# A change to a kernel

A Trainium2 kernel in Tile. Each change is traced through the code before it is run; then its result is given, and at the end why.

## The inputs

From the reference program:

~~~python
D_MODEL = 1024
BATCH = 1
SEQ = 1024
DEPTH = 2
DEC_BATCH = 8
DEC_SEQ = 16
PAST_LEN = 1024
CHUNK = 64
N_A = DEPTH // 2
N_B = DEPTH - N_A
N_MEM = 256
DA_HEADS = 4
DA_QK = 64
DA_V = 2 * DA_QK
DA_W = DA_HEADS * DA_V
SW_HEADS = 8
SW_KV = 2
SW_GROUP = SW_HEADS // SW_KV
SW_HD = 64
SW_W = SW_HEADS * SW_HD
WINDOW = 128
MEM_HEADS = 4
MEM_HD = 128
MEM_W = MEM_HEADS * MEM_HD
MIX_W = DA_W + MEM_W
A_SIZES = (DA_HEADS * 2 * DA_QK, DA_HEADS * 2 * DA_QK, DA_W, DA_W, MEM_W, MEM_W)
B_SIZES = (SW_W, SW_W, MEM_W, MEM_W)
ROPE_THETA = 500000.0
ROT_FRAC = 4
Q_BLOCK = 128
DN_ALPHA = (2 * DEPTH) ** 0.25
DN_BETA = (8 * DEPTH) ** -0.25
LN_EPS = 1e-5
NEG = -1e30
kernel_name = "yoco_diffattn_swa_sink_stream_step"
_drawn_inputs = setup_inputs
def setup_inputs(seed: int = 0) -> dict:
    key = jax.random.key(seed)
    ks = jax.random.split(key, 24)
    def nrm(k, shape, scale=1.0):
        return jax.random.normal(k, shape, jnp.float32) * scale
    wr = min(WINDOW, PAST_LEN)
    return {
        "x_prompt": nrm(ks[0], (BATCH, SEQ, D_MODEL)),
        "x_sample": nrm(ks[1], (DEC_BATCH, DEC_SEQ, D_MODEL)),
        "mem_prompt": nrm(ks[2], (BATCH, N_MEM, D_MODEL)),
        "cache_diff_k": nrm(ks[3], (N_A, DEC_BATCH, PAST_LEN, DA_HEADS, 2, DA_QK)),
        "cache_diff_v": nrm(ks[4], (N_A, DEC_BATCH, PAST_LEN, DA_HEADS, DA_V)),
        "cache_swa_k": nrm(ks[5], (DEC_BATCH, wr, SW_KV, SW_HD)),
        "cache_swa_v": nrm(ks[6], (DEC_BATCH, wr, SW_KV, SW_HD)),
        "cache_mem_k": nrm(ks[7], (DEPTH, DEC_BATCH, N_MEM, MEM_HEADS, MEM_HD)),
        "cache_mem_v": nrm(ks[8], (DEPTH, DEC_BATCH, N_MEM, MEM_HEADS, MEM_HD)),
        "w_in_a": nrm(ks[9], (N_A, D_MODEL, sum(A_SIZES)), D_MODEL ** -0.5),
        "lam_q1": nrm(ks[10], (N_A, DA_QK), 0.1),
        "lam_k1": nrm(ks[11], (N_A, DA_QK), 0.1),
        "lam_q2": nrm(ks[12], (N_A, DA_QK), 0.1),
        "lam_k2": nrm(ks[13], (N_A, DA_QK), 0.1),
        "diff_norm_g": 1.0 + nrm(ks[14], (N_A, DA_V), 0.02),
        "w_in_b": nrm(ks[15], (N_B, D_MODEL, sum(B_SIZES)), D_MODEL ** -0.5),
        "sinks": nrm(ks[16], (N_B, SW_HEADS), 0.5),
        "w_kv_shared": nrm(ks[17], (D_MODEL, 2 * SW_KV * SW_HD), D_MODEL ** -0.5),
        "w_mem_kv": nrm(ks[18], (DEPTH, D_MODEL, 2 * MEM_W), D_MODEL ** -0.5),
        "w_out": nrm(ks[19], (DEPTH, MIX_W, D_MODEL), MIX_W ** -0.5 * DN_BETA),
        "ln_g": 1.0 + nrm(ks[20], (DEPTH, D_MODEL), 0.02),
        "ln_b": nrm(ks[21], (DEPTH, D_MODEL), 0.02),
    }
def setup_inputs(seed=0):
    import zlib
    import numpy as np
    out = dict(_drawn_inputs(seed))
    spreads = {}
    factors = {'cache_mem_k': 3.276,
     'lam_q1': 200.0,
     'lam_k1': 2.707,
     'lam_q2': 54.448,
     'lam_k2': 8.695,
     'diff_norm_g': 95.085,
     'sinks': 64.0}
    for name, (base, spread) in spreads.items():
        noise = np.random.default_rng([zlib.crc32(name.encode()), seed]).standard_normal(out[name].shape)
        drawn = base * np.exp(spread * noise) if base else spread * noise
        out[name] = __import__('jax').numpy.asarray(drawn.astype(out[name].dtype))
    for name, factor in factors.items():
        out[name] = (out[name] * factor).astype(out[name].dtype)
    return out
~~~

## The kernel

This version passes the check below. Parts that the changes do not touch are left out, as marked.

~~~python
import collections
import math
import numpy as np
import concourse.bass as bass
import concourse.tile as tile
from concourse import mybir
from concourse._compat import with_exitstack
F32 = mybir.dt.float32
F32R = mybir.dt.float32r
AF = mybir.ActivationFunctionType
ALU = mybir.AluOpType
AX = mybir.AxisListType
PSUM = bass.MemoryType.PSUM
D = 1024
NK = 8
NT = 9
NPT = 8
DB = 8
NEG = -float(2.0 ** 100)
TOP = float(np.finfo(np.float32).max)
ALPHA = 4 ** 0.25
EPS = 1e-5
LAM_INIT = 0.8 - 0.6 * math.exp(-0.3 * 0)
MEM_SCALE = 128 ** -0.5
QK_SCALE = 0.125
LAG = 3
TIE = False
PROMPT = 4000
ORDER = [
[('gA', 0), ('kvA', 1), ('gA', 1), ('M', 0, 0), ('mq0', 1), ('M', 0, 1), ('mq0', 0), ('mq0', 2), ('mq0', 3), ('M', 1, 0), ('M', 1, 1), ('mg0', 0), ('mg0', 1), ('mg0', 2), ('mg0', 3)], [('gs', 0), ('gs', 1), ('mq1', 0), ('mq1', 1), ('mq1', 2), ('gs', 2), ('gs', 3), ('mg1', 0), ('mq1', 3), ('mg1', 3), ('mg1', 1), ('mg1', 2)]]
HEADS = [1, 2]
URGENT = 4000
RAWS = {"wraw": 3, "draw": 4, "ev": 2}
RATES = {('A', 0): (1.0, 3.5, 4), ('A', 1): (0.8, 1.76, 4), ('m', 0): (1.6, 3.25, 7), ('B', 0): (2.17, 2.16, 5), ('B', 1): (0.9, 3.0, 4), ('m', 1): (1.32, 2.18, 5)}
DECODE = 1.76
DECODE_FIRST = (8, 0, 1, 2, 3, 4, 5, 6, 7)
START = 0.8
POOLS = 5
BUILD = 2.53
class Side:
    def __init__(self, gen, done):
        self.gen, self.done, self.need, self.due = gen, done, None, 0.0
    def advance(self, n):
        self.due += n
        while self.due >= 1:
            self.due -= 1
            if self.need is None or self.need in self.done:
                self.need = next(self.gen, None)
    def flush(self):
        for _ in self.gen:
            pass
class Kernel:
    def __init__(self, ctx, tc, d):
        self.tc, self.nc, self.d = tc, tc.nc, d
        pool = lambda name, bufs, **kw: ctx.enter_context(tc.tile_pool(name=name, bufs=bufs, **kw))
        self.one = pool("one", 1)
        self.two = pool("two", 2)
        self.wpool = pool("wpool", 8)
        self.dram = pool("dram", 1, space=bass.MemoryType.DRAM)
        self.psum = pool("psum", 2, space=PSUM)
        self.uid, self.tiles = 0, {}
        self.fillers, self.done = collections.deque(), set()
        self.plan, self.loaded = [], {}
        self.recent, self.last = collections.deque(maxlen=LAG), None
        self.urgent = self.held = False
        self.rate = self.credit = 0.0
        self.turns = 0
        self.count, self.key, self.wz = 0, None, {}
    def nm(self, s):
        self.uid += 1
        return f"{s}_{self.uid}"
    def take(self, pool, shape, dt, tag, bufs):
        x = pool.tile(shape, dt, tag=tag, name=self.nm(tag), bufs=bufs)
        self.tiles[x.tensor.name] = tag, bufs, pool is self.psum
        return x
    def t1(self, shape, tag, dt=F32):
        return self.take(self.one, shape, dt, tag, 1)
    def t2(self, shape, tag, dt=F32, bufs=None):
        bufs = bufs or 2
        return self.take(self.two, shape, dt, tag, bufs)
    def ps(self, tag):
        bufs = {"pj": 2, "sc": 2, "tp": 2, "dc": 1, "do": 1}[tag]
        return self.take(self.psum, [128, 512], F32, tag, bufs)
    def split(self, hi, lo, src, eh="act", el="dve"):
        nc = self.nc
        if eh == "act":
            nc.scalar.copy(hi, src)
        else:
            nc.vector.tensor_copy(hi, src)
        (nc.vector if el == "dve" else nc.gpsimd).tensor_tensor(lo, src, hi, op=ALU.subtract)
    def load(self, tag, src):
        raw = self.t2([128, 512], tag, bufs=RAWS[tag])[:, :math.prod(src.shape[1:])]
        if len(src.shape) == 3:
            raw = raw.rearrange("p (a b) -> p a b", b=src.shape[2])
        self.nc.sync.dma_start(raw, src)
        return raw
    def load_split(self, hi, lo, tag, src, eh="act", el="dve"):
        self.split(hi, lo, self.load(tag, src), eh, el)
    def mm(self, *args, **kw):
        self.last = self.nc.tensor.matmul(*args, **kw).ins.name
    def tr(self, out, in_):
        k = in_.shape[0]
        self.last = self.nc.tensor.transpose(out, in_, self.ident[:k, :k]).ins.name
    def mm3(self, out, lh, ll, rh, rl, start=True, stop=True):
        self.mm(out, lh, rh, start=start, stop=False)
        self.mm(out, lh, rl, start=False, stop=False)
        self.mm(out, ll, rh, start=False, stop=stop)
    def background(self, name, gen):
        self.fillers.append((name, gen))
    def step(self):
        while self.fillers:
            if next(self.fillers[0][1], self) is not self:
                return True
            self.done.add(self.fillers.popleft()[0])
        return False
    def dose(self):
        if not self.urgent:
            self.recent.append(self.last)
        self.credit += DECODE if self.urgent else self.rate
        if not self.urgent and not self.held:
            self.steps()
    def steps(self):
        while self.credit >= 1:
            self.credit -= 1
            self.step()
    def first(self, gen, offset):
        while True:
            self.urgent = True
            with self.tc.high_priority(offset=offset):
                x = next(gen, self)
            self.urgent = False
            self.steps()
            if x is self:
                return
            yield x
    def need(self, name):
        while name not in self.done:
            self.step()
    def finish(self, *names):
        while self.fillers and not (names and all(x in self.done for x in names)):
            self.step()
    def fmm(self, *args, **kw):
        ins = self.nc.tensor.matmul(*args, **kw).ins
        if self.recent and TIE:
            order = mybir.DependencyInfo(mybir.DependencyClass.NoSync, mybir.DependencyReason.DATA)
            self.tc.add_manual_dep(ins, self.recent[0], order, reason="background")
    def phase(self, key):
        if self.key != key:
            self.key = key
            if key:
                self.rate, self.dec_rate, self.depth = RATES[key]
    def pipe(self, units, dec, builds):
        live, units = [], iter(units)
        while True:
            new = []
            if len(live) < self.depth:
                new = [f() for f in [next(units, None)] if f]
            if not live and not new:
                return
            self.count += len(new)
            self.held = True
            old, live = live, []
            for g in new + old:
                with self.tc.high_priority(offset=PROMPT):
                    on = next(g, self) is not self
                if on:
                    live.append(g)
                self.steps()
            self.held = False
            new = [g for g in live if g in new]
            live = live[len(new):] + live[:len(new)]
            dec.advance(self.dec_rate)
            builds.advance(BUILD)
    def since(self, n):
        while self.count < n:
            yield
    def side(self, gen):
        return Side(gen, self.done)
# ... lines 179 to 191 left out
    def setup(self):
# ... lines 193 to 230 left out
        self.mix = [[self.dram.tile([128, 512], F32, name=f"mix{l}_{t}") for t in range(NT)] for l in range(2)]
        self.q = [self.dram.tile([512, NT * 128], F32, name=f"q{l}") for l in range(2)]
        self.od = [self.dram.tile([128, 256], F32, name=f"od{p}") for p in range(2)]
        self.om = [self.dram.tile([128, 512], F32, name=f"om{l}") for l in range(2)]
        self.mixm = [[self.dram.tile([128, 4, 256], F32, name=f"mixm{l}_{pr}") for pr in range(4)] for l in range(2)]
        self.x1 = [self.dram.tile([128, 1024], F32, name=f"x1_{t}") for t in range(NT)]
        self.pre = {}
        kv = ((("kvA", 0), 256), (("kvA", 1), 256), (("kvB", 0), 128))
        self.kT = {k: self.dram.tile([n, NT * 128], F32, name=f"kT_{k[0]}_{k[1]}") for k, n in kv}
        self.v = {k: self.dram.tile([128, NT, n], F32, name=f"v_{k[0]}_{k[1]}") for k, n in kv}
    def load_x(self):
        self.TT = [self.t1([128, NK, NT * 128], x, F32R) for x in ("th", "tl")]
        self.T = [[x[:, :, t * 128:(t + 1) * 128] for x in self.TT] for t in range(NT)]
        for t in DECODE_FIRST:
            th, tl = self.T[t]
            for c in range(2):
                k = slice(4 * c, 4 * c + 4)
                raw = self.t2([128, 4, 128], "P0" if c else "kh", bufs=3 - c)
                self.nc.sync.dma_start(raw, self.d["xT"][t][:, k, :])
                self.split(th[:, k, :], tl[:, k, :], raw, "act", "dve")
    def weights(self, key, n=NK):
        while len(self.loaded.get(key, ((),))[0]) < n:
            self.preload(1)
        return self.loaded.pop(key)
    def planned(self, key, src):
        per = 512 // src.shape[2]
        self.plan += [(key, src[:, k:k + per, :]) for k in range(0, src.shape[1], per)]
    def preload(self, n, el="pool"):
        for key, src in self.plan[:n]:
            h, lo = (self.take(self.wpool, [128, 512], F32R, x, 8) for x in ("wh", "wl"))
            c = src.shape[2]
            view = lambda x: x.rearrange("p (a b) -> p a b", b=c)
            self.load_split(view(h), view(lo), "wraw", src, "act", el)
            w = self.loaded.setdefault(key, ([], []))
            for x, y in ((h, w[0]), (lo, w[1])):
                y += [x[:, j * c:(j + 1) * c] for j in range(src.shape[1])]
        del self.plan[:n]
    def product_T(self, w, tok):
        acc = self.ps("pj")[:, 0:384]
        for k in range(NK):
            self.fmm(acc, w[0][k], self.TT[0][:, k, tok], start=(k == 0), stop=False)
            self.fmm(acc, w[0][k], self.TT[1][:, k, tok], start=False, stop=False)
            self.fmm(acc, w[1][k], self.TT[0][:, k, tok], start=False, stop=(k == NK - 1))
            if k < NK - 1:
                yield
        return acc
# ... lines 277 to 321 left out
    def load_q(self, l, pair, t):
        self.need((("q", l), t // 3))
        x = self.t2([128, 256], "ldq").rearrange("p (a b) -> p a b", b=128)
        src = self.q[l][pair * 128:(pair + 1) * 128, t * 128:(t + 1) * 128].rearrange("(c d) t -> d c t", d=64)
        for i in range(2):
            self.nc.sync.dma_start(x[64 * i:64 * i + 64], src)
        qh, ql = self.q_tiles()
        self.split(qh, ql, x, "act", "pool")
        return [(qh[:, c], ql[:, c]) for c in range(2)]
    def load_q8(self, l, j):
        x = self.t2([128, 256], "ldq8", bufs=1).rearrange("p (a b) -> p a b", b=128)
        src = self.q[l][j * 256:(j + 1) * 256, NPT * 128:].rearrange("(h r) t -> r h t", r=128)
        self.nc.sync.dma_start(x, src)
        return x
    def reload_T(self, key, tag, tok, bufs=2, n=1):
        w = tok.stop - tok.start
        x = self.t2([128, 256], tag, bufs=bufs)[:, :n * w].rearrange("p (a b) -> p a b", b=w)
        for i in range(n):
            self.nc.sync.dma_start(x[:, i, :], self.pre[(*key[:-1], key[-1] + i), "T"][:, tok])
        return x
    def proj(self, t, w, n=512):
        th, tl = self.T[t]
        acc = self.ps("pj")
        mm = self.fmm
        for k in range(NK):
            mm(acc[:, :n], th[:, k, :], w[0][k], start=(k == 0), stop=False)
            mm(acc[:, :n], th[:, k, :], w[1][k], start=False, stop=False)
            mm(acc[:, :n], tl[:, k, :], w[0][k], start=False, stop=(k == NK - 1))
            if k < NK - 1:
                yield
        return acc
    def rope(self, x, t, n):
        nc = self.nc
        r = x[:, :, 0:16]
        tb = self.t2([128, n, 16], "ropeb", bufs=1)
        c = self.rc[:, t, :].unsqueeze(1).unsqueeze(1).broadcast_to([128, n, 2, 8])
        s0 = self.rs[:, t, 0:8].unsqueeze(1).broadcast_to([128, n, 8])
        s1 = self.rs[:, t, 8:16].unsqueeze(1).broadcast_to([128, n, 8])
        nc.gpsimd.tensor_tensor(tb[:, :, 0:8], x[:, :, 8:16], s0, op=ALU.mult)
        nc.gpsimd.tensor_tensor(tb[:, :, 8:16], x[:, :, 0:8], s1, op=ALU.mult)
        r4 = r.rearrange("p a (c b) -> p a c b", b=8)
        nc.gpsimd.tensor_tensor(r4, r4, c, op=ALU.mult)
        nc.gpsimd.tensor_tensor(r, r, tb, op=ALU.add)
    def gate(self, u, g):
        self.nc.scalar.activation(u, g, AF.Tanh, scale=0.5)
        self.nc.vector.scalar_tensor_tensor(u, u, 1.0, g, op0=ALU.add, op1=ALU.mult)
    def scratch(self, key, t, n):
        return self.pre.setdefault((key, t), self.dram.tile([128, n], F32, name=f"pre_{key[0]}_{key[1]}_{t}"))
    def load_k(self, key, rows, tok, x):
        w = tok.stop - tok.start
        for i in range(2):
            self.nc.sync.dma_start(x[64 * i:64 * i + 64, :w], self.kT[key][rows, tok])
        return x[:, :w]
    def load_v(self, key, t, n, cols, x):
        w = cols.stop - cols.start
        x = x[:, :n * w].rearrange("p (a b) -> p a b", b=w)
        self.nc.sync.dma_start(x, self.v[key][:, t:t + n, cols])
        return x
    def reload_cols(self, key, t, u):
        y = self.t2([128, 256], "ldu")[:, :u.stop - u.start]
        self.nc.sync.dma_start(y, self.pre[key, t][:, u])
        return y
    def evac(self, ev, acc, t, n):
        self.nc.scalar.copy(ev[:, :n * 64], acc[:, :n * 64])
        self.rope(ev[:, :n * 64].rearrange("p (a b) -> p a b", b=64), t, n)
        return n * 64
# ... lines 388 to 416 left out
    def load_k8(self, key, n):
        x = self.t2([128, 256], "ldq8", bufs=1)[:, :n * 128].rearrange("p (a b) -> p a b", b=128)
        self.nc.sync.dma_start(x, self.kT[key][:, NPT * 128:].rearrange("(h r) t -> r h t", r=128))
        return x
    def store_T(self, dst, src):
        n = src.shape[1]
        x = self.t2([128, 256], "mraw")[:, :n]
        self.nc.vector.transpose(x, src)
        for i in range(4):
            rows = slice(32 * i, 32 * i + 32)
            self.nc.sync.dma_start(dst.rearrange("(j c) t -> c j t", c=32)[:, :, rows], x[rows].rearrange("c (j r) -> c j r", r=32))
    def q_tiles(self):
        return [self.t2([128, 2, 128], x, F32R, bufs=2) for x in ("qh", "ql")]
    def stack_k(self, dst, x):
        self.nc.scalar.copy(dst, x)
        self.nc.gpsimd.tensor_tensor(dst[64:128], x[64:128], dst[64:128], op=ALU.subtract)
    def diff_prompt(self, p, h, t, built):
# ... lines 434 to 441 left out
        for c in range(2):
            nh = (n + 511) // 512
            scs = []
            m2 = self.t2([128, 2], "m2", bufs=3)
            for i in range(nh):
                kn = min(512, n - 512 * i)
# ... lines 448 to 452 left out
                if i == nh - 1:
                    nc.vector.memset(sc[0:64, kn - 64:kn], NEG)
                nc.vector.tensor_reduce(m2[:, i:i + 1], sc[:, :kn], axis=AX.X, op=ALU.max, negate=True)
                scs.append((sc, kn))
            nmx = m2[:, 0:1]
            if nh == 2:
                nc.vector.tensor_tensor(nmx, nmx, m2[:, 1:2], op=ALU.min)
            pt = self.t2([128, 1024], f"P{c}", bufs=2 - c)
            st = self.t2([128, 2], f"s{c}", bufs=2)
            for i, (sc, kn) in enumerate(scs):
                nc.scalar.activation(pt[:, 512 * i:512 * i + kn], sc[:, :kn], AF.Exp, bias=nmx, accum_out=st[:, i:i + 1])
            if nh == 2:
                nc.vector.tensor_tensor(st[:, 0:1], st[:, 0:1], st[:, 1:2], op=ALU.add)
            P.append(pt)
            s.append(st[:, 0:1])
        yield
        r1 = self.t2([128, 1], "r1", bufs=2)
# ... lines 470 to 474 left out
        A = P[0]
# ... lines 476 to 495 left out
    def split_T(self, blocks):
        n = len(blocks)
        tp = self.ps("tp").rearrange("p (a b) -> p a b", b=128)
        for j, x in enumerate(blocks):
            self.tr(tp[:, j, :], x)
        self.dose()
        ah = self.t2([128, 4, 128], "ah", F32R)
        al = self.t2([128, 4, 128], "al", F32R)
        self.split(ah[:, :n], al[:, :n], tp[:, :n], "act", "dve")
        return ah[:, :n], al[:, :n]
    def head_rms(self, out, o, gu, junk, x=""):
        nc = self.nc
        ss = self.t2([128, 2], "ss" + x, bufs=2)
        nc.vector.tensor_scalar(junk, o, -(2.0 ** 65), 2.0 ** 65, op0=ALU.max, op1=ALU.min)
        nc.scalar.activation(junk, junk, AF.Square, scale=2.0 ** -34, accum_out=ss[:, 0:1])
        rr = self.t2([128, 1], "rr" + x, bufs=2)
        nc.vector.tensor_scalar(rr, ss[:, 0:1], 2.0 ** 60, 2.0 ** 61, op0=ALU.min, op1=ALU.mult)
        nc.vector.tensor_scalar(rr, rr, EPS, None, op0=ALU.add)
        nc.gpsimd.tensor_tensor(rr, rr, self.nhalf[:, 0:1], op=ALU.pow)
        nc.vector.tensor_scalar(ss[:, 1:2], ss[:, 0:1], 2.0 ** 60, None, op0=ALU.is_lt)
        nc.vector.tensor_tensor(rr, rr, ss[:, 1:2], op=ALU.mult)
        nc.vector.scalar_tensor_tensor(out, o, rr, gu, op0=ALU.mult, op1=ALU.mult)
    def qbd_tile(self):
        x = self.t1([128, 512], "qbd", F32R)
        self.nc.gpsimd.memset(x.bitcast(F32), 0.0)
        return x
    def blocks(self, x, off, sb, sh):
        x = x[:, off:off + 16]
        return bass.AP(x.tensor, x.offset, [x.ap[0], [sb, 2], [sh, 2], [1, 16]])
    def add_parts(self, out, o, x, nm):
        self.nc.vector.tensor_tensor_reduce(out, o, x, -1.0, TOP, ALU.add, ALU.min, nm)
    def dk_tiles(self, n=512):
        return [self.t2([128, 512], x, F32R, bufs=4)[:, :n] for x in ("dkh", "dkl")]
    def p_tile(self, dt=F32):
        return self.t2([128, 512], "dP", dt, bufs=3)
    def raw_split(self, src, eh="act", el="dve"):
        h, lo = self.dk_tiles()
        self.turns += 1
        self.load_split(h, lo, "draw", src, eh, "pool" if self.turns % POOLS == 0 else el)
        return h, lo
    def diff_dec_units(self, p):
        c = {}
        return ([lambda bp=bp: self.diff_dec_s(p, bp, c) for bp in range(4)],
                [lambda bp=bp: self.diff_dec_v(p, bp, c) for bp in range(4)])
    def diff_dec_s(self, p, bp, c):
# ... lines 541 to 562 left out
        P = [None, None]
# ... lines 564 to 570 left out
        nc.vector.tensor_reduce(sn[:, 64:80], sn[:, 0:64].rearrange("p (x k) -> p k x", k=16), axis=AX.X, op=ALU.add)
        nc.vector.tensor_reduce(nm[:, 2:3], sn[:, 64:80], axis=AX.X, op=ALU.max, negate=True)
        nc.scalar.activation(Pn[:, 0:16], sn[:, 64:80], AF.Exp, bias=nm[:, 2:3], accum_out=st[:, 2:3])
        yield
# ... lines 575 to 600 left out
        for b in range(2):
            r = [slice(64 * b + 32 * i, 64 * b + 32 * i + 32) for i in range(2)]
            for i in range(2):
                x, w = P[i], nm[:, 4 + i:5 + i]
                at, of = r[i], r[1 - i]
                nc.scalar.activation(y[at], x[of], AF.Copy, scale=w[of])
                nc.vector.scalar_tensor_tensor(P[0][at], x[at], w[at], y[at], op0=ALU.mult, op1=ALU.add)
            w = nm[:, 6:7]
            nc.scalar.activation(z[r[0]], Pn[r[1], 0:16], AF.Copy, scale=w[r[1]])
# ... lines 610 to 613 left out
    def diff_dec_v(self, p, bp, c):
        nc = self.nc
        P = c[bp]
        at = self.ps("dc")
        av = at.rearrange("p (f j b x) -> p j b f x", f=2, b=2, x=32)
        for j in range(4):
            self.tr(av[:, j], P[:, j * 128:(j + 1) * 128])
        self.dose()
        aT = [self.p_tile(F32R).rearrange("p (a y x) -> p a y x", y=2, x=64) for _ in range(2)]
        for i, x in enumerate(aT):
            self.split(x[:, :, 0, :], x[:, :, 1, :], at[:, i * 256:(i + 1) * 256].rearrange("p (a x) -> p a x", x=64), "act", "dve")
        atn = self.ps("dc")
        self.tr(atn[0:48, 0:128], self.Pn)
# ... lines 627 to 658 left out
    def pick(self, dst, o, b0):
        ob = self.t2([128, 512], "ob", bufs=1)[0:64]
        self.nc.scalar.copy(ob, o[64:128])
        self.nc.vector.tensor_tensor(ob, o[0:64], ob, op=ALU.add)
        for x in range(4):
            b = b0 + x // 2
            src = ob[x * 16:x * 16 + 16, x * 128:(x + 1) * 128]
            self.nc.sync.dma_start(dst[b * 16:b * 16 + 16, (x % 2) * 128:(x % 2) * 128 + 128], src)
    def new_v(self, key, b0, nb, n):
        raw = self.t2([128, 512], "draw", bufs=RAWS["draw"])[0:16]
        src = self.v[key][:, NPT].rearrange("(b q) c -> q b c", q=16)[:, b0:b0 + nb, :]
        self.nc.sync.dma_start(raw[:, 0:nb * n].rearrange("q (b c) -> q b c", c=n), src)
        self.split(self.vn[0:16], self.vn[32:48], raw, "dve", "dve")
    def layer_a_kv(self, p):
        d = self.d
        rows = lambda t: slice(t * 128, (t + 1) * 128)
        cols = slice(p * 256, (p + 1) * 256)
        return self.project_kv(("kvA", p), 4,
                        lambda t, k: self.nc.sync.dma_start(d["kd"][rows(t), cols], k),
                        lambda t, v: self.nc.sync.dma_start(d["vd"][rows(t), cols], v), DECODE_FIRST)
    def kv_tile(self, tag, shape):
        return self.t2(shape, tag, F32R, bufs=3)
# ... lines 681 to 717 left out
    def project_mem(self, l, part):
        nc, d, out = self.nc, self.d, ("mk", "mv")[part]
        acc = [self.ps("pj") for _ in range(2)]
        for k in range(NK):
# ... lines 722 to 725 left out
            for j in range(2):
# ... lines 727 to 729 left out
                self.fmm(acc[j], ml, wh, start=False, stop=(k == NK - 1))
                if j == 0 or k < NK - 1:
                    yield
            self.preload(2)
# ... lines 734 to 739 left out
    def load_mem(self, name, l):
        x = self.t2([128, 1024], "P0")
        for i in range(2):
            self.nc.sync.dma_start(x[:, i * 512:i * 512 + 512], self.pre[(name, l), i])
        return x[:, 0:512], x[:, 512:1024]
    def build_mem(self, l, n0, n1):
        mk, mv = [], []
        def fill():
# ... lines 748 to 750 left out
            for i, raw in enumerate(self.load_mem("mk", l)):
                tp = self.ps("tp").rearrange("p (a b) -> p a b", b=128)
                for j in range(4):
                    self.tr(tp[:, j, :], raw[:, j * 128:(j + 1) * 128])
                at = lambda x: x[:, :, i * 128:(i + 1) * 128]
                self.split(at(mk[0]), at(mk[1]), tp)
                yield
            yield from self.since(n1)
# ... lines 759 to 763 left out
    def mem_prompt(self, l, h, pr, built):
# ... lines 765 to 772 left out
        yield
        while not mk:
            build.advance(1)
        sc = self.ps("sc")
# ... lines 777 to 779 left out
        nmx = self.t2([128, 4], "nmx4", bufs=2)[:, 0:2]
        nc.vector.tensor_reduce(nmx, sc[:, 0:512].rearrange("p (a b) -> p a b", b=256), axis=AX.X, op=ALU.max, negate=True)
        P = self.t2([128, 1024], "P0")
        s = self.t2([128, 4], "s4", bufs=2)[:, 0:2]
# ... lines 784 to 803 left out
    def mem_dec_units(self, l):
        c = {}
        ids = [(p, bq) for p in range(2) for bq in range(2)]
        return ([lambda p=p, bq=bq: self.mem_dec_s(l, p, bq, c) for p, bq in ids],
                [lambda p=p, bq=bq: self.mem_dec_v(l, p, bq, c) for p, bq in ids])
    def mem_dec_s(self, l, p, bq, c):
# ... lines 810 to 839 left out
        P = self.p_tile()
# ... lines 841 to 852 left out
    def mem_dec_v(self, l, p, bq, c):
        nc, d = self.nc, self.d
        P = c[p, bq]
# ... lines 856 to 872 left out
    def mem_units(self, l, built):
        pairs = range(4) if l else range(3, -1, -1)
        unit = lambda h, pr: lambda: self.mem_prompt(l, h, pr, built)
        turn = lambda pr: [lambda t=t: self.turn(l, t) for t in (2 * pr, 2 * pr + 1)] + [lambda: self.out_units(l, pr)]
        first = HEADS[l]
        units = [unit(h, pr) for h in range(first) for pr in pairs]
        last = [(pr, unit(h, pr)) for pr in pairs for h in range(first, 4)]
        n = 4 - first
        units += [u for _, u in last[:n]]
        for i, pr in enumerate(pairs):
            units += [u for _, u in last[n * i + n:n * i + n + 1]] + [lambda: iter([0, 0])] * (2 * (i == 3)) + turn(pr) + [u for _, u in last[n * i + n + 1:n * i + 2 * n]]
        return units
    def out_units(self, l, pr):
        for _ in range(3):
            yield
        for t in (2 * pr, 2 * pr + 1):
            self.background(("z", l, t), self.out_first(l, t))
# ... lines 890 to 908 left out
    def layer_end(self, l, dec):
        dec.flush()
        self.turn_new(l)
        self.background(("z", l, NPT), self.out_first(l, NPT))
        self.finish()
    def norm_stats(self, zz):
        nc = self.nc
        st = self.t2([128, 2, 6], "bn")
        for i in range(2):
            nc.vector.bn_stats(st[:, i, :], zz[i])
        mv = self.t2([128, 2], "bna")
        nc.vector.bn_aggr(mv, st)
        rr = self.t2([128, 1], "lnr")
        nc.vector.tensor_scalar(rr, mv[:, 1:2], EPS, None, op0=ALU.add)
        nc.gpsimd.tensor_tensor(rr, rr, self.nhalf[:, 0:1], op=ALU.pow)
        return mv, rr
# ... lines 925 to 944 left out
    def layer_b_kv(self):
        nc, d = self.nc, self.d
        def put(name):
            def f(t, x):
                if t >= 7:
                    nc.sync.dma_start(d[name][t - 7], x)
            return f
        return self.project_kv(("kvB", 0), 2, put("swk"), put("swv"), range(NT))
    def layer_b_build(self):
        K = [self.kv_tile("kh", [128, 1024]) for _ in range(2)]
        V = [self.kv_tile("vh", [128, 8, 128]) for _ in range(2)]
# ... lines 956 to 966 left out
    def layer_b(self, K, V, dec):
        self.phase(None)
        built = self.build_mem(1, 16, 19)
        units = [lambda j=j, t=t: self.swa_prompt(j, t, K, V) for j in range(2) for t in range(NPT)]
        self.count = 0
        self.pipe(units + self.mem_units(1, built), dec, built[2])
        self.layer_end(1, dec)
    def swa_prompt(self, j, t, K, V):
# ... lines 975 to 983 left out
        P = self.t2([128, 4, 256], "P0")
        s = self.t2([128, 4], "s4", bufs=2)
        for x2 in range(2):
# ... lines 987 to 996 left out
            xs = slice(2 * x2, 2 * x2 + 2)
            nc.vector.tensor_reduce(nmx[:, xs], sv[:, :, :n], axis=AX.X, op=ALU.max, negate=True)
            nc.vector.tensor_tensor(nmx[:, xs], nmx[:, xs], ns[:, xs], op=ALU.min)
            for xx in range(2):
# ... lines 1001 to 1015 left out
        for kv in range(2):
            for kb in range(nb):
                for i in range(2):
                    x = a[kb][i][:, 2 * kv:2 * kv + 2]
                    self.mm(o[:, kv], V[kv][:, k0 // 128 + kb], x, start=(kb + i == 0), stop=(kb == nb - 1 and i == 1))
            self.dose()
        yield
# ... lines 1023 to 1029 left out
    def swa_dec_units(self):
        c = {}
        return ([lambda b=b: self.swa_dec_s(b, c) for b in range(DB)], [lambda b=b: self.swa_dec_v(b, c) for b in range(DB)])
    def swa_dec_s(self, b, c):
# ... lines 1034 to 1066 left out
        nmx = self.t2([128, 1], "nmx", bufs=2)
        nc.vector.tensor_reduce(nmx, sc[:, 0:144], axis=AX.X, op=ALU.max, negate=True)
        nc.vector.tensor_tensor(nmx, nmx, self.nsinkr, op=ALU.min)
        P = c[b] = self.p_tile()
# ... lines 1071 to 1119 left out
    def to_T(self, t, *halves):
        th, tl = self.T[t]
        for c in range(2):
            tp = self.ps("tp").rearrange("p (a b) -> p a b", b=128)
            for j in range(4):
                self.tr(tp[:, j, :], halves[c][:, j * 128:(j + 1) * 128])
            self.split(th[:, 4 * c:4 * c + 4, :], tl[:, 4 * c:4 * c + 4, :], tp, "act", "dve")
    def x_rows(self, l, t, g):
        src = self.d["xn"][t] if l == 0 else self.x1[t]
        xr = self.t2([128, 512], "ev", bufs=RAWS["ev"])
        self.nc.sync.dma_start(xr, src[:, g * 512:(g + 1) * 512])
        return xr
    def out_first(self, l, t):
        if l not in self.wz:
            self.wz[l] = self.weights(("O", l, 0))
        if t == NPT:
            self.preload(8)
        acc = yield from self.proj(t, self.wz[l])
        xr = self.x_rows(l, t, 0)
        self.nc.vector.scalar_tensor_tensor(xr, xr, ALPHA, acc, op0=ALU.mult, op1=ALU.add)
        self.nc.sync.dma_start(self.scratch(("z", l), t, 512), xr)
        yield
# ... lines 1142 to 1168 left out
    def filler(self, *key):
        if key[0] == "M":
            return self.project_mem(*key[1:])
        if key[0] == "kvA":
            return self.layer_a_kv(key[1])
        if key[0] == "gA":
            return self.project_gate(key)
        if key[0] == "gs":
            return self.project_T(key, order=(0, 1, 2))
        return self.project_T(key, MEM_SCALE if key[0][1] == "q" else None)
    def run(self):
        d = self.d
        src = {("kvB", 0): d["wKV"]}
        for j in range(4):
            src["gs", j] = d["wBT"][j]
        for l in range(2):
            src["kvA", l], src["gA", l] = d["wA"][l], d["wGA"][l]
            for i in range(2):
                src["M", l, i], src["O", l, i] = d["wM"][l, i], d["wO"][l, i]
            for j in range(4):
                src["q", l, j] = d["wQT"][l, j]
                for i, x in enumerate("qg"):
                    src[f"m{x}{l}", j] = (d["wBT"][4:12] if l else d["wAT"])[2 * j + i]
        plan = []
        for l in range(2):
            plan += [("kvB", 0) if l else ("kvA", 0)] + [("q", l, j) for j in range(4)] + ORDER[l] + [("O", l, g) for g in range(2)]
        plan = [(key, src[key]) for key in plan]
        for key, src in plan:
            if key[0] == "M":
                for k in range(0, NK, 2):
                    self.planned(("MT", *key[1:], k), d["memT"][:, k:k + 2, :])
                    self.planned((*key, k), src[:, k:k + 2, :])
            else:
                self.planned(key, src)
        for k in range(NK):
            self.preload(1, ("pool", "dve")[k % 2])
        self.load_x()
        self.setup()
        self.background(("kvA", 0), self.layer_a_kv(0))
        self.background(("q", 0), self.project_q(0, (2, 0, 1)))
        for key in ORDER[0]:
            self.background(key, self.filler(*key))
        self.finish(("kvA", 0))
        units = [self.diff_dec_units(0), self.diff_dec_units(1), self.mem_dec_units(0)]
        dec = self.side(self.weave(*[[u for g in units for u in g[i]] for i in range(2)]))
        self.layer_a(dec)
        def store(dst, z):
            for c in range(2):
                cols = slice(c * 512, (c + 1) * 512)
                self.nc.sync.dma_start(dst[:, cols], z[:, cols])
        def turn(t, z):
            store(self.x1[t], z)
            self.to_T(t, z[:, 0:512], z[:, 512:1024])
        self.background(("O", 0, 1), self.out_second(0, turn))
        d = self.d
        self.nc.sync.dma_start(d["swko"], d["csk_n"][:, 16:128, :])
        self.nc.sync.dma_start(d["swvo"], d["csv_n"][:, 16:128, :])
        self.background(("kvB", 0), self.layer_b_kv())
        self.finish()
        self.background(("q", 1), self.project_q(1, (0, 1, 2)))
        for key in ORDER[1]:
            self.background(key, self.filler(*key))
        self.phase(("B", 0))
        self.credit, self.rate = 0.0, 8.0
        K, V = self.layer_b_build()
        self.need((("q", 1), 0))
        units = [self.swa_dec_units(), self.mem_dec_units(1)]
        dec = self.side(self.weave(*[[u for g in units for u in g[i]] for i in range(2)]))
        self.layer_b(K, V, dec)
        self.background(("O", 1, 1), self.out_second(1, lambda t, z: store(d["y"][t], z)))
        self.finish()
class Order:
    ENGINES = ("PE", "DVE", "Activation", "Pool", "SP")
    HANDOVER = {("Activation", "Pool"): 77, ("DVE", "Pool"): 79, ("PE", "Pool"): 68, ("Activation", "PE"): 54, ("DVE", "PE"): 55,
                ("Pool", "PE"): 54}
    LANDING, RATE, ISSUE, WAKE = 2000.0, 15.5, 460.0, 70.0
    STEP = {"DVE": (1.06, 145), "Activation": (0.83, 170), "Pool": (2.16, 190)}
    AHEAD = {"DVE": 80, "Activation": 100, "Pool": 45}
    def __init__(self, tc, tiles, ident):
        self.tc, self.tiles, self.ident = tc, tiles, ident
        self.ins = [i for i in tc.nc.all_instructions() if self.traced(i)]
        self.engine = [self.ENGINES.index(str(i.engine).split(".")[-1]) for i in self.ins]
        self.depend()
        self.cost()
        self.slots()
    def traced(self, i):
        return i.bass_priority is not None and i.outs and hasattr(list(i.outs)[0], "bass_ap")
    def regions(self, a):
        t, ap, off = a.bass_ap.tensor, [list(x) for x in a.bass_ap.ap], a.bass_ap.offset
        key = (t.name, off, str(ap))
        if key in self.seen:
            return self.seen[key]
        tag = self.tiles.get(t.name)
        parts, size = 1, math.prod(t.shape)
        if tag:
            size = math.prod(t.shape[1:])
            (step, n), ap = ap[0], ap[1:]
            p, off = divmod(off, size)
            last = p + (n - 1) * (step // size)
            parts = sum(1 << x for x in range(p // 16, last // 16 + 1))
        if tag and tag[2]:
            parts, mask = 255, 1
        else:
            grain = 1 if size <= 512 else 16
            dims = sorted((x for x in ap if x[1] > 1), reverse=True)
            run = 1
            while dims and dims[-1][0] == run:
                run *= dims.pop()[1]
            starts = [off]
            for s, n in dims:
                starts = [x + s * k for x in starts for k in range(n)]
            mask = 0
            for x in starts:
                lo, hi = x // grain, (x + run - 1) // grain
                mask |= ((1 << (hi - lo + 1)) - 1) << lo
        self.seen[key] = t.name, parts, mask
        return self.seen[key]
    def depend(self):
        self.seen, past = {}, collections.defaultdict(list)
        self.pred, self.uses = [], []
        for i, ins in enumerate(self.ins):
            pred, names = set(), set()
            ops = [(w, self.regions(a)) for w, x in ((0, ins.ins), (1, ins.outs)) for a in x if hasattr(a, "bass_ap")]
            for w, (name, p, m) in ops:
                names.add(name)
                pred.update(j for j, w2, p2, m2 in past[name] if j != i and (w or w2) and p & p2 and m & m2)
                past[name].append((i, w, p, m))
            for w, (name, p, m) in ops:
                if w:
                    past[name] = [x for x in past[name] if x[0] == i or x[2] & ~p or x[3] & ~m]
            self.pred.append(pred)
            self.uses.append([x for x in names if x in self.tiles])
        self.succ = [[] for _ in self.ins]
        for i, pred in enumerate(self.pred):
            for j in pred:
                self.succ[j].append(i)
    def cost(self):
        self.hold, self.time, self.move = [], [], []
        size = lambda a: math.prod(n for _, n in list(a.bass_ap.ap)[1:])
        for i, e in zip(self.ins, self.engine):
            ops = [a for a in (*i.ins, *i.outs) if hasattr(a, "bass_ap")]
            out, name, move = list(i.outs)[0], self.ENGINES[e], None
            n = max(size(a) for a in ops)
            if name == "PE":
                h = 108.0 if any(a.bass_ap.tensor.name == self.ident for a in ops) else max(108.0, size(out) / 2.25 + 2.5)
                t = h + 163
            elif name == "SP":
                h = t = self.ISSUE
                first = [next((n for _, n in a.bass_ap.ap if n != 1), 1) for a in (ops[0], out)]
                k = max(x for x in range(1, 17) if all(y % x == 0 for y in first))
                move = k, 4.0 * math.prod(n for _, n in out.bass_ap.ap) / k / self.RATE
            else:
                per, base = self.STEP[name]
                t = base + per * n
                if name == "Activation" and i.opcode == "Activation":
                    t += 150 if len(list(i.outs)) > 1 else 50
                if name == "Pool" and i.opcode != "TensorTensor":
                    t = 180 + 0.7 * n
                elif name == "Pool" and n == 1:
                    t = 557
                h = max(30, t - self.AHEAD[name])
            self.hold.append(h)
            self.time.append(t)
            self.move.append(move)
    def slots(self):
        self.left = collections.Counter(x for u in self.uses for x in u)
        self.first, self.place, self.bufs, count = {}, {}, {}, collections.Counter()
        for i, u in enumerate(self.uses):
            for x in u:
                if x not in self.first:
                    tag = self.tiles[x][0]
                    self.bufs[tag] = self.tiles[x][1]
                    self.first[x], self.place[x] = i, count[tag]
                    count[tag] += 1
    def schedule(self, rank):
        n, ne = len(self.ins), len(self.ENGINES)
        hand = [[self.HANDOVER.get((a, b), 36) for b in self.ENGINES] for a in self.ENGINES]
        free = {tag: [0.0] * b for tag, b in self.bufs.items()}
        given, have, left, until = collections.Counter(), set(), dict(self.left), collections.defaultdict(float)
        wait, at, clock = [len(p) for p in self.pred], [0.0] * n, [0.0] * ne
        rings, slow = [0.0] * 16, 0.0
        ready, seq = [set() for _ in range(ne)], [[] for _ in range(ne)]
        for i in range(n):
            if not wait[i]:
                ready[self.engine[i]].add(i)
        def slot(i):
            t = 0.0
            for x in self.uses[i]:
                if x not in have:
                    tag = self.tiles[x][0]
                    if self.first[x] != i or self.place[x] != given[tag] or not free[tag]:
                        return None
                    t = max(t, min(free[tag]))
            return t
        for _ in range(n):
            best = None
            for e in range(ne):
                for i in ready[e]:
                    t = max(clock[e], at[i])
                    if best and (t, e) > best[:2]:
                        continue
                    s = slot(i)
                    if s is not None:
                        x = (max(t, s), e, rank[i], i)
                        if best is None or x < best:
                            best = x
            start, e, _, i = best
            ready[e].discard(i)
            seq[e].append(i)
            h, t = self.hold[i], start + self.time[i]
            if e == 0:
                gap = start - clock[e]
                if gap > 60:
                    h += 106 if h > 110 else 50
                if gap > 2500:
                    slow = start + 3400
                if start < slow:
                    h *= 1.85
            elif self.move[i]:
                k, d = self.move[i]
                for r in sorted(range(16), key=lambda r: rings[r])[:k]:
                    rings[r] = max(start + h, rings[r]) + d
                    t = max(t, rings[r] + self.LANDING)
            else:
                if start > clock[e] + 1:
                    h += self.WAKE
                t += self.WAKE
            clock[e] = start + h
            for x in self.uses[i]:
                tag = self.tiles[x][0]
                if x not in have:
                    have.add(x)
                    given[tag] += 1
                    free[tag].remove(min(free[tag]))
                until[x] = max(until[x], t + 50)
                left[x] -= 1
                if not left[x]:
                    free[tag].append(until[x])
            for j in self.succ[i]:
                b = self.engine[j]
                same = start + self.hold[i] if e == 0 else t if self.move[i] else t - (30 if e == 3 else 60)
                at[j] = max(at[j], same if b == e else t if self.move[i] else t + hand[e][b])
                wait[j] -= 1
                if not wait[j]:
                    ready[b].add(j)
        return seq
    def keep(self):
        edge = mybir.DependencyInfo(mybir.DependencyClass.NoSync, mybir.DependencyReason.DATA)
        for seq in self.schedule([i.bass_priority for i in self.ins]):
            for a, b in zip(seq, seq[1:]):
                self.tc.add_manual_dep(self.ins[b], self.ins[a].name, edge, reason="order")
@with_exitstack
def stream_step(ctx, tc, d):
    k = Kernel(ctx, tc, d)
    k.run()
    Order(tc, k.tiles, k.ident.tensor.name).keep()
def _rope_tables(pos):
    inv = np.float32(500000.0) ** (-np.arange(8, dtype=np.float32) / np.float32(8))
    ang = pos.astype(np.float32)[:, None] * inv[None, :].astype(np.float32)
    return np.cos(ang), np.sin(ang)
def _layout(i):
    f = lambda a: np.ascontiguousarray(a)
    o = {}
    xp, xs = i["x_prompt"][0], i["x_sample"].reshape(128, D)
    xn = np.concatenate([xp, xs]).reshape(NT, 128, D)
    o["xn"] = xn
    o["xT"] = xn.reshape(NT, 128, NK, 128).transpose(0, 3, 2, 1)
    o["memT"] = i["mem_prompt"][0].reshape(256, NK, 128).transpose(2, 1, 0)
    def wlay(w):
        return w.reshape(NK, 128, -1).transpose(1, 0, 2)
    wa = i["w_in_a"][0]
    q, k, v, gd, mq, gm = (wa[:, j * 512:(j + 1) * 512] for j in range(6))
    halves = [slice(p * 256, (p + 1) * 256) for p in range(2)]
    o["wA"] = np.stack([wlay(np.concatenate([k[:, c], v[:, c]], 1)) for c in halves])
    o["wGA"] = np.stack([wlay(gd[:, c]) for c in halves])
    def qT(a):
        a = a.reshape(D, 8, 64)
        rot = a[:, :, :16].reshape(D, 8, 2, 8).transpose(0, 2, 1, 3)
        return np.stack([wlay(x.reshape(D, 128)) for x in (rot, *(a[:, :, 16 * j:16 * j + 16] for j in range(1, 4)))])
    qa = q
    chunks = lambda a: [wlay(a[:, c * 128:(c + 1) * 128]) for c in range(a.shape[1] // 128)]
    pairs = lambda a, b: [x for ab in zip(chunks(a), chunks(b)) for x in ab]
    o["wAT"] = np.stack(pairs(mq, gm))
    wb = i["w_in_b"][0]
    q, s, mq, gm = (wb[:, j * 512:(j + 1) * 512] for j in range(4))
    perm = lambda a: a.reshape(D, 2, 4, 64).transpose(0, 2, 1, 3).reshape(D, 512)
    q, s = perm(q), perm(s)
    o["wBT"] = np.stack(chunks(s) + pairs(mq, gm))
    o["wQT"] = np.stack([qT(qa), qT(q)])
    o["wKV"] = wlay(i["w_kv_shared"])
    o["wM"] = np.stack([np.stack([wlay(i["w_mem_kv"][l][:, j * 512:(j + 1) * 512]) for j in range(2)]) for l in range(2)])
    wo = i["w_out"].copy()
    wo[1, :512] = wo[1, :512].reshape(2, 4, 64, D).transpose(1, 0, 2, 3).reshape(512, D)
    o["wO"] = np.stack([np.stack([wlay(wo[l][:, j * 512:(j + 1) * 512]) for j in range(2)]) for l in range(2)])
    dk = i["cache_diff_k"][0].reshape(4, 2, 2, 512, 2, 2, 128)
    o["dk"] = dk.transpose(4, 0, 2, 6, 1, 5, 3).reshape(2, 4, 2, 128, 2048)
    dv = i["cache_diff_v"][0].reshape(4, 2, 8, 128, 2, 2, 128)
# ... lines 1466 to 1481 left out
    pos = np.concatenate([np.arange(1024), 1024 + np.tile(np.arange(16), 8)]).reshape(NT, 128)
# ... lines 1483 to 1495 left out
_OUTS = {
# ... lines 1497 to 1499 left out
def kernel(**inputs):
# ... lines 1501 to 1505 left out
    for n, a in arrays.items():
        d[n] = nc.dram_tensor(n, a.shape, mybir.dt.from_np(a.dtype), kind="ExternalInput").ap()
    for n, s in _OUTS.items():
        d[n] = nc.dram_tensor(n, s, F32, kind="ExternalOutput").ap()
# ... lines 1510 to 1527 left out
~~~

## The check

Each version is built for the chip and then run in the instruction-level simulator with its race detector on. The run must end, and the outputs must be finite and agree with the reference within bounds. A version can fail by a data race, a semaphore race, a deadlock, NaN or inf, wrong values, a read of memory that it has not written, or a refusal by the build. The simulator fills memory that was never written with NaN and refuses most reads of bytes that still belong to an earlier tile. Tile gives a tile its slot at its first write; tiles of one tag take their slots in the order in which the code first writes them, while other ready work may be reordered; a deadlock over slots is found when the kernel is built. The race detector takes semaphore waits and drains, with what follows from them, as order. Queue order serves between TensorE's matmuls and transposes, except in the row-tile case below; on another engine it does not order a compute instruction's write after an earlier compute instruction's read, whatever the distance. It also counts as data races, when nothing orders them, two engines on one PSUM bank and 32-partition quadrant, reads included; two matmuls from different row tiles of one tiling mode into one bank and quadrant; and two Pool instructions in which different Q7 cores both read or both write the same 16 partitions, the cores being counted from each operand's start partition. A wait on an engine's compute instruction covers its earlier compute instructions. Most reads of SBUF or PSUM bytes last written under another tensor's name are refused, padding included.

## Change 1, to the kernel above

~~~diff
--- before.py
+++ after.py
@@ -1241,7 +1241,7 @@
     ENGINES = ("PE", "DVE", "Activation", "Pool", "SP")
     HANDOVER = {("Activation", "Pool"): 77, ("DVE", "Pool"): 79, ("PE", "Pool"): 68, ("Activation", "PE"): 54, ("DVE", "PE"): 55,
                 ("Pool", "PE"): 54}
-    LANDING, RATE, ISSUE, WAKE = 2000.0, 15.5, 460.0, 70.0
+    LANDING, RATE, ISSUE, WAKE = 1600.0, 17.0, 460.0, 45.0
     STEP = {"DVE": (1.06, 145), "Activation": (0.83, 170), "Pool": (2.16, 190)}
     AHEAD = {"DVE": 80, "Activation": 100, "Pool": 45}
     def __init__(self, tc, tiles, ident):
@@ -1303,7 +1303,7 @@
             for j in pred:
                 self.succ[j].append(i)
     def cost(self):
-        self.hold, self.time, self.move = [], [], []
+        self.hold, self.time, self.move, self.port = [], [], [], []
         size = lambda a: math.prod(n for _, n in list(a.bass_ap.ap)[1:])
         for i, e in zip(self.ins, self.engine):
             ops = [a for a in (*i.ins, *i.outs) if hasattr(a, "bass_ap")]
@@ -1327,6 +1327,16 @@
                 elif name == "Pool" and n == 1:
                     t = 557
                 h = max(30, t - self.AHEAD[name])
+            port = 0
+            if name == "Pool":
+                port = 3 if i.opcode == "TensorTensor" and n >= 16 else 2
+            elif name == "DVE" and not any(self.tiles.get(a.bass_ap.tensor.name, (0, 0, 0))[2] for a in ops):
+                wide = sum(size(a) > 1 for a in ops[:-1])
+                if i.opcode == "TensorTensor" or i.opcode == "TensorScalarPtr" and (wide > 1 or len(ops) > 3 or n >= 64):
+                    port = 1
+                elif i.opcode == "TensorCopy" and n >= 64:
+                    port = 1
+            self.port.append(port)
             self.hold.append(h)
             self.time.append(t)
             self.move.append(move)
@@ -1346,7 +1356,7 @@
         free = {tag: [0.0] * b for tag, b in self.bufs.items()}
         given, have, left, until = collections.Counter(), set(), dict(self.left), collections.defaultdict(float)
         wait, at, clock = [len(p) for p in self.pred], [0.0] * n, [0.0] * ne
-        rings, slow = [0.0] * 16, 0.0
+        rings, slow, held = [0.0] * 16, 0.0, [0.0] * 4
         ready, seq = [set() for _ in range(ne)], [[] for _ in range(ne)]
         for i in range(n):
             if not wait[i]:
@@ -1364,7 +1374,7 @@
             best = None
             for e in range(ne):
                 for i in ready[e]:
-                    t = max(clock[e], at[i])
+                    t = max(clock[e], at[i], held[self.port[i]])
                     if best and (t, e) > best[:2]:
                         continue
                     s = slot(i)
@@ -1394,6 +1404,10 @@
                     h += self.WAKE
                 t += self.WAKE
             clock[e] = start + h
+            if self.port[i] == 1:
+                held[2] = held[3] = max(held[2], start + h)
+            elif self.port[i] == 3:
+                held[1] = max(held[1], start + h)
             for x in self.uses[i]:
                 tag = self.tiles[x][0]
                 if x not in have:
~~~

### Trace

1. The diff, hunk by hunk.
 - Hunk 1: class constants of `Order`: `LANDING` 2000 to 1600, `RATE` 15.5 to 17, `WAKE` 70 to 45. No buffer.
 - Hunk 2: `cost` creates a fourth list, `self.port`.
 - Hunk 3: `cost` classifies each instruction as port 0, 1, 2 or 3 and appends it.
 - Hunk 4: `schedule` adds `held = [0.0] * 4`.
 - Hunk 5: the candidate start time takes `held[self.port[i]]` into its maximum.
 - Hunk 6: after an issue, port 1 raises `held[2]` and `held[3]`; port 3 raises `held[1]`.
 No tile, tag, PSUM bank, shape, DMA or engine instruction is changed; only Python that computes a per-engine order.

2. What the order does to the program. `keep` walks `zip(seq, seq[1:])` and calls `self.tc.add_manual_dep(self.ins[b], self.ins[a].name, edge, ...)` with class `NoSync`. These edges add ordering on one engine's queue. The data dependencies that produce semaphores are tracked by Tile from tile accesses and are not removed. So a changed `seq` changes which legal order is emitted; semaphores are then assigned for that order.

3. Could the new order contradict a data dependency and form a cycle? An instruction enters `ready` only when `wait[j]` reaches 0, that is after every member of `self.pred[j]` has been popped. The pop sequence over all engines is therefore a topological order of `pred`, and each `seq[e]` is a subsequence of it. The times affect only which ready instruction is popped. Edges a to b always point forward in the pop sequence. `depend` is untouched, so its coverage is as before. No cycle arises among pred edges and manual edges.

4. Could the new order break slots? `slot(i)` returns None unless the tile is already in `have`, or `self.first[x] == i`, `self.place[x] == given[tag]` and `free[tag]` is non-empty. A tile is thus taken in the code's first-use order and, once the tag's `bufs` slots have all been handed out, only when an earlier tile of the tag has had every use popped (`left[x]` 0, then `free[tag].append`). So in the pop sequence the release of a slot precedes its next tile's first access. Slot edges also point forward, whichever free slot Tile picks, provided its choice can follow the same order. The count-based gate does not use times except in `t`.
 One gap: an instruction with two new tiles of one tag would see `place` equal `given` for only the first; that would have stopped the old version as well, since the condition does not depend on time.

5. Can the greedy pop run into a dead end, with `best` None and the unpacking `start, e, _, i = best` raising? This depends on the path: a different order could take slots of several tags such that none can proceed. Tags are given in code order within each tag. Is there a global guarantee? Take the earliest unpopped instruction i in the code order (`self.ins` index). All its preds have smaller index, so it is ready. If it first uses x, every earlier tile of its tag has its first use at a smaller index, so `given[tag] == place[x]` holds. The only block is `free[tag]` being empty: `bufs` tiles held live by instructions later than i. But tiles given are exactly those with place below x's, since grants follow place; the code order itself being feasible means that at i at least one of those has all its uses at smaller indices, hence popped and free. So if the traced order is feasible with its slots, i can always be popped. `self.ins` is the list from `all_instructions()`, in traced code order at that point; whether every tag releases by code order holds in unseen bodies too is not printed. The traces use generators with bounded pools: for example `draw` 4, `dP` 3, `P0` 2. A tile whose last use in code order comes after a later tile's first use beyond `bufs` would break that condition, and that the passing version builds does not exclude one, since other ready work may be reordered. So the argument carries to the new order only if there is none.

6. Is the pruning still sound with the new term? The line `if best and (t, e) > best[:2]: continue` compares a lower bound t with best's start; the final start is `max(t, s)`, never below t. Adding `held` into t before the test keeps that. `held[0]` stays 0.0: no line assigns index 0, so PE, SP, ACT are unaffected by it. Finite values mean that no candidate is excluded permanently; `held` only delays modelled time.

7. Do the new expressions execute? `self.tiles.get(name, (0, 0, 0))[2]`: `self.tiles` values are `(tag, bufs, pool is self.psum)`, three entries, fine; DRAM names fall to the default. `size(a)` is the local lambda over `bass_ap.ap[1:]`; `ops` is already filtered by `hasattr(a, "bass_ap")`. `n` is `max(size(a) for a in ops)`. `ops[:-1]` is a list slice; the outputs come last. `wide` is computed before use. `A or B and (...)` parses as intended. For SP and PE, `port = 0` precedes the branch, so `port` is always bound. One append per loop body, at loop level after the if/elif/else: indentation puts `port = 0` with `per, base` finished, at the level of `if name == "PE"`. Is the length equal to that of `ins`? Yes.

8. Hunk 6 placement: it follows `clock[e] = start + h`, outside the elif chain, and before releases. `held[2] = held[3] = max(held[2], start + h)` keeps both finite. First trip: all held 0.0. A DVE add of h=600 at start 1000 sets both to 1600; a Pool candidate at 1200 is moved to 1600. A Pool tensor_tensor of h=1000 from 1600 sets `held[1]` to 2600; a DVE port-1 candidate waits in model only. Last trip: the loop runs n times as before.

9. Could a new engine order expose a race? Same-engine reordering on DVE or Pool: each conflicting pair through tiles is tracked by Tile, and waits are placed after scheduling. `regions` gives all PSUM operands mask 1 and parts 255, so pairs on one bank tile stay ordered. Pool's Q7 cores: Pool code such as `rope` has chains `tb` then `r`, with real dependencies. `stack_k` has `x[64:128]`, `dst[64:128]`, the same start partitions. Does a new Pool neighbour pair with shifted operand partitions arise? Printed Pool operands start input and output alike, in `split` with `el="pool"` likewise, but `stack_k`'s start at 64 and `rope`'s at 0, so the passing version has such pairs too; `setup` and partly left-out bodies cannot be judged. A core shared by partitions stays in order with itself.

10. DVE cross-quadrant hang pairs: instructions like `tensor_tensor(ob, o[0:64], ob)` have both inputs at start 0. `scalar_tensor_tensor(P[0][at], x[at], w[at], y[at])` has all in `at`. No instruction with two SBUF inputs in different quadrants is printed, and Tile places the waits for such a case. Transposing DMAs are not printed either (`dma_start` has no transpose flag).

11. DRAM scratch reads after writes, such as `self.pre[...]` and `self.q[l]`: these are DRAM pool tiles, whose RAW is tracked by Tile; `depend` keys them by tensor name, so pops respect them too. In `regions`, masks for them use `grain` as before. `scratch` builds a tile even on a hit, through `setdefault`; unchanged.

12. Weighing. The change alters only modelled times; legality of `seq` rests on `wait`, `slot` and `keep`, untouched. The riskiest new thing is a different interleaving that meets a slot dead end; it is closed by `self.place[x] != given[tag] or not free[tag]` together with step 5, as far as that step holds. Remaining risk: Tile's own scheduler meeting an order it cannot follow, or an unseen hazard in left-out bodies that another order uncovers. The forecast is a pass.

Verdict before the run: it passes the check (chance of passing: 93 in 100).

### Result

The version deadlocked.

~~~text
DeadlockException: Deadlock detected!
  line 1524, in kernel: with tile.TileContext(nc, schedule_with_timeline_sim=True) as tc:
~~~

## Trying a fix

The message reports a build deadlock and names only the `TileContext` line 1524; it prints no tile or cycle. The likely source is a difference between `depend` and Tile. Step 9 counts PSUM pairs as ordered because `regions` gives them mask 1, but `depend` also demands `w or w2`, so two reads get no edge. Within one PSUM tile, Tile serializes two engines on one bank, reads included. In `diff_dec_v`, Tile holds the second Activation copy of `at` behind the first DVE subtract. The model may issue that copy, a later Activation instruction, its DVE consumer, and only then the subtract. The `keep` edges then close a cycle. The new constants and `held` terms likely expose such an order. A repair has to supply the missing cross-engine read edges; `depend` covers every PSUM tile at once.

~~~diff
--- before.py
+++ after.py
@@ -1292,5 +1292,6 @@
             for w, (name, p, m) in ops:
                 names.add(name)
-                pred.update(j for j, w2, p2, m2 in past[name] if j != i and (w or w2) and p & p2 and m & m2)
+                bank = name in self.tiles and self.tiles[name][2]
+                pred.update(j for j, w2, p2, m2 in past[name] if j != i and (w or w2 or bank and self.engine[j] != self.engine[i]) and p & p2 and m & m2)
                 past[name].append((i, w, p, m))
             for w, (name, p, m) in ops:
~~~

Every read of a PSUM tile now follows earlier reads by other engines in code order, so the emitted queues cannot contradict Tile's bank edges between two engines. The added edges all point forward in the code, so they create no cycle and need no extra slot; `self.engine` exists before `depend` runs. The main risk is that the unprinted cycle has another origin, such as a slot rule or a coarser overlap that Tile applies, in which case the deadlock remains. Chance of passing: 62 in 100.

The patched version passed the check.

The run confirms that the added read edges remove the deadlock, with the new constants and `held` kept; on a chip the patched version was not run. It does not show which pair closed the cycle: the two splits of `at` remain a likely example. The edges also change the order that `schedule` picks, so one passing run alone does not exclude that another missing edge played a part. It gives up only the freedom to swap reads that Tile orders anyway, and it covers every PSUM tile, so no pair of PSUM reads on two engines is left without its order.

## Why change 1 failed

The rule is Tile's: it keeps two engines' accesses to one PSUM bank within a tensor in code order, reads included. The Trainium skill's PSUM page gives the reason, that reads of one bank and quadrant by two engines collide. An order pinned with `NoSync` edges has to agree with every such edge. `depend` drew no edge for two such reads themselves before the change: the passing kernel has the same condition, and only its old times kept the chosen order free of a cycle.

On a chip. The build stops while the instructions are being ordered, so no program exists and nothing reaches a chip.

The trace in hindsight. Step 3 drew too much from a true result. It showed that the pop sequence is a topological order of `pred`, which holds, and took `pred` to contain everything Tile enforces: "`depend` is untouched, so its coverage is as before". Unchanged coverage was never compared with Tile's own same-bank rule. Step 9 makes a false statement on the same point: mask 1 and parts 255 make any two accesses to a PSUM tile overlap, but `(w or w2)` then drops two reads, so "pairs on one bank tile stay ordered" does not hold for them. Step 2's "legal order" leans on the same assumption, and so does step 12; the risk that it left over, an order that Tile's scheduler cannot follow, is the one that came. Step 5 answers only whether `schedule` itself can run out of candidates, and here it did not.

The two splits of `at` in `diff_dec_v`, set beside that condition, would have shown a pair that Tile orders and `depend` does not. Whether the new times close a cycle could not be computed from the printed code, but the exposure could be seen.

To carry over. When a change retimes a hand-made order that is pinned with manual edges, check that its dependency model implies every edge Tile adds, directly or through other edges, including those between two engines that only read one PSUM bank; being a topological order of a smaller graph does not exclude a cycle.
